# A change to a kernel

A Trainium2 kernel in raw Bass for eight cores. Each change is traced through the code before it is run; then its result is given, and at the end why.

## The inputs

From the reference program:

~~~python
D_MODEL = 1024
BATCH = 8
SEQ = 2048
DEPTH = 1
MEM_LEN = 256
ROPE_THETA = 500000.0
EPS = 1e-6
NEG = -1e30
Q_BLOCK = 128
N_BRANCH = 3
BRANCH_WIDTH = 512
A_HEADS = 8
A_HEAD_DIM = 64
A_ROT = A_HEAD_DIM // 4
IDX_HEADS = 8
IDX_DIM = 64
TOPK_MAX = 256
B_HEADS = 8
B_NOPE = 64
B_ROPE = 32
B_VDIM = 64
B_QK = B_NOPE + B_ROPE
B_Q_RANK = 384
B_KV_RANK = 256
M_HEADS = 4
M_HEAD_DIM = 128
SPLITS = (
    A_HEADS * A_HEAD_DIM,
    A_HEADS * A_HEAD_DIM,
    A_HEADS * A_HEAD_DIM,
    IDX_HEADS * IDX_DIM,
    IDX_DIM,
    IDX_HEADS,
    BRANCH_WIDTH,
    B_Q_RANK,
    B_KV_RANK,
    B_ROPE,
    BRANCH_WIDTH,
    M_HEADS * M_HEAD_DIM,
    BRANCH_WIDTH,
    N_BRANCH * D_MODEL,
)
D_IN = (4 * A_HEADS * A_HEAD_DIM + IDX_DIM + IDX_HEADS + BRANCH_WIDTH
        + B_Q_RANK + B_KV_RANK + B_ROPE + BRANCH_WIDTH
        + M_HEADS * M_HEAD_DIM + BRANCH_WIDTH + N_BRANCH * D_MODEL)
def setup_inputs(seed: int = 0) -> dict:
    key = jax.random.key(seed)
    ks = jax.random.split(key, 24)
    f32 = jnp.float32
    def w(k, shape, fan_in):
        return jax.random.normal(k, shape, f32) * (fan_in ** -0.5)
    def gain(k, shape):
        return 1.0 + 0.02 * jax.random.normal(k, shape, f32)
    x = jax.random.normal(ks[0], (BATCH, SEQ, D_MODEL), f32)
    mem = jax.random.normal(ks[1], (BATCH, MEM_LEN, D_MODEL), f32)
    offsets = jax.random.randint(ks[2], (BATCH, 1), 0, 4096, dtype=jnp.int32)
    positions = offsets + jnp.arange(SEQ, dtype=jnp.int32)[None, :]
    return {
        "x": x,
        "mem": mem,
        "positions": positions,
        "g_norm": gain(ks[3], (DEPTH, D_MODEL)),
        "w_in": w(ks[4], (DEPTH, D_MODEL, D_IN), D_MODEL),
        "g_qn_a": gain(ks[5], (DEPTH, A_HEAD_DIM)),
        "g_kn_a": gain(ks[6], (DEPTH, A_HEAD_DIM)),
        "g_cq": gain(ks[7], (DEPTH, B_Q_RANK)),
        "g_ckv": gain(ks[8], (DEPTH, B_KV_RANK)),
        "w_uq": w(ks[9], (DEPTH, B_Q_RANK, B_HEADS * B_QK), B_Q_RANK),
        "w_ukv": w(ks[10], (DEPTH, B_KV_RANK, B_HEADS * (B_NOPE + B_VDIM)), B_KV_RANK),
        "g_qn_b": gain(ks[11], (DEPTH, B_QK)),
        "g_kn_b": gain(ks[12], (DEPTH, B_QK)),
        "g_mem": gain(ks[13], (DEPTH, D_MODEL)),
        "w_mem_kv": w(ks[14], (DEPTH, D_MODEL, 2 * M_HEADS * M_HEAD_DIM), D_MODEL),
        "g_qn_m": gain(ks[15], (DEPTH, M_HEAD_DIM)),
        "g_kn_m": gain(ks[16], (DEPTH, M_HEAD_DIM)),
        "w_branch": w(ks[17], (DEPTH, N_BRANCH, BRANCH_WIDTH, D_MODEL), BRANCH_WIDTH),
        "w_out": w(ks[18], (DEPTH, D_MODEL, D_MODEL), D_MODEL),
    }
~~~

## The kernel

This version passes the check below. Parts that the changes do not touch are left out, as marked.

~~~python
from contextlib import ExitStack
import numpy as np
import concourse.bass as bass
import concourse.mybir as mybir
from concourse.alu_op_type import AluOpType as ALU
from concourse.bass_utils import run_bass_kernel_spmd
F32 = mybir.dt.float32
BF16 = mybir.dt.bfloat16
I32 = mybir.dt.int32
AF = mybir.ActivationFunctionType
AX = mybir.AxisListType
S = 2048
D = 1024
NT = 16
# ... lines 15 to 24 left out
def build_program():
# ... lines 26 to 41 left out
    pe, act, dve, pool, sp = nc.tensor, nc.scalar, nc.vector, nc.gpsimd, nc.sync
    with ExitStack() as es:
        uniq = [0]
        def sbt(stack, name, shape, dt):
            uniq[0] += 1
            return stack.enter_context(nc.sbuf_tensor("sb%d_%s" % (uniq[0], name), list(shape), dt))
        def ring(stack, name, shape, dt, n):
            return [sbt(stack, name, shape, dt) for _ in range(n)]
        def sig(name):
            return Sig(nc, es, name)
        pairs = [es.enter_context(nc.psum_tensor("bank%d" % k, [128, 2, 512], F32)) for k in range(4)]
# ... lines 53 to 60 left out
        def weave(parts):
            left = [[lo, k, gen, lo, hi] for k, (gen, lo, hi) in enumerate(parts)]
            while left:
                part = min(left, key=lambda p: (p[0], p[1]))
# ... lines 65 to 69 left out
        def run(*stages):
            for name in ("sp", "pool", "pe", "act", "dve"):
                weave([(gens[name], lo, hi) for gens, leave, lo, hi in stages if name in gens])
            for gens, leave, lo, hi in stages:
                leave()
            barrier()
        gk = sbt(es, "gk", [128, 27], F32)
        gh = sbt(es, "gh", [128, 96], F32)
        identb = sbt(es, "identb", [128, 128], BF16)
# ... lines 79 to 94 left out
        pl = sig("pool_own")
        def pl_inc(inst):
            inst.then_inc(pl.s, 1)
            pl.b += 1
            return pl.b
        def ac_inc(inst):
            inst.then_inc(ac.s, 1)
            ac.b += 1
            return ac.b
# ... lines 104 to 109 stand in the diff
                    sp.dma_start(out=t[:], in_=d_[:, :]).then_inc(const_ld[k].s, 16)
                yield 0.01
            def dve_const():
                dve.wait_ge(const_ld[0].s, 16)
                dve.tensor_copy(out=identb[:], in_=cstf[:, 0:128]).then_inc(ident_ready.s, 1)
                dve.memset(epst[:], EPS).then_inc(ident_ready.s, 1)
                yield 0.05
                dve.tensor_scalar(out=cbig[:], in0=cstf[:, 128:256], scalar1=BIG, scalar2=None, op0=ALU.mult)
                dve.tensor_copy(out=tri01[:], in_=cstf[:, 280:408])
# ... lines 119 to 121 left out
                n = dv_inc(dve.tensor_copy(out=posf[:], in_=posi[:]))
                yield 0.1
                dve.wait_ge(dv.s, n)
                n = dv_inc(dve.tensor_tensor(out=u_t[:], in0=posf[:].unsqueeze(2).to_broadcast([128, NT, 24]),
                                             in1=invf.unsqueeze(1).to_broadcast([128, NT, 24]), op=ALU.mult))
                for k, shift in enumerate((0.0, 0.25)):
# ... lines 128 to 134 left out
                    n = dv_inc(dve.tensor_copy(out=ki_t[:], in_=vk))
                    yield at + 0.1
                    dve.wait_ge(dv.s, n)
                    n = dv_inc(dve.tensor_copy(out=kf_t[:], in_=ki_t[:]))
                    yield at + 0.15
                    dve.wait_ge(dv.s, n)
                    n = dv_inc(dve.tensor_tensor(out=vk, in0=vk, in1=kf_t[:], op=ALU.subtract))
                    yield at + 0.2
                    dve.wait_ge(dv.s, n)
                    n = dv_inc(dve.tensor_scalar(out=m1_t[:], in0=vk, scalar1=0.5, scalar2=None, op0=ALU.is_gt))
                    yield at + 0.25
                    dve.wait_ge(dv.s, n)
                    n = dv_inc(dve.tensor_tensor(out=vk, in0=vk, in1=m1_t[:], op=ALU.subtract))
                    yield at + 0.3
                    dve.wait_ge(dv.s, n)
                    n = dv_inc(dve.tensor_scalar(out=m1_t[:], in0=vk, scalar1=-0.5, scalar2=None, op0=ALU.is_lt))
                    yield at + 0.35
                    dve.wait_ge(dv.s, n)
# ... lines 153 to 166 stand in the diff
        wb = ring(es, "wb", [128, 8, 512], BF16, 2)
        stg_ld = [sig("stg_ld0"), sig("stg_ld1")]
        stg_free = [sig("stg_free0"), sig("stg_free1")]
        w_ready = [sig("w_ready0"), sig("w_ready1")]
        w_free = [sig("w_free0"), sig("w_free1")]
        W = {"ki": (win_d, C_KI, 72, GK_NORM, 0), "qi": (win_d, C_QI, 512, GK_NORM, 1), "va": (win_d, C_VA, 512, GK_NORM, 0),
             "za": (win_d, C_ZA, 512, GK_NORM, 1), "ka": (win_d, C_KA, 512, GK_NORM, 0), "qa": (win_d, C_QA, 512, GK_NORM, 1),
# ... lines 174 to 177 left out
        for n_ in W:
            W_USE[n_] = sum(1 for m_ in W_USE if W[m_][4] == W[n_][4]) + 1
# ... lines 180 to 182 left out
        def load_stage(names, blocks=()):
            todo = []
            for name in names:
                src, c0, ncols, gain, k = W[name]
                for s0 in range(0, ncols, 128):
                    n = min(128, ncols - s0)
                    todo.append((src[0:1024, c0 + s0:c0 + s0 + n], 8, n, wb[k][:, 0:8, s0:s0 + n], gain,
                                 w_ready[k] if s0 + n == ncols else None, (w_free[k], W_USE[name] - 1) if s0 == 0 and W_USE[name] > 1 else None))
            todo += list(blocks)
            use_of = []
            for _ in todo:
                k = chunk_no[0] % 2
                chunk_no[0] += 1
                stg_loads[k] += 1
                use_of.append((k, stg_uses[k], stg_loads[k]))
                stg_uses[k] += 1
            def sp_load():
                for m, (src_ap, kch, n, dst_ap, gain, ready, after) in enumerate(todo):
                    k, use, loads = use_of[m]
                    if use > 0:
                        sp.wait_ge(stg_free[k].s, use)
                    sp.dma_start(out=stg[k][:, 0:kch, 0:n], in_=src_ap.rearrange("(kc p) n -> p kc n", p=128)).then_inc(stg_ld[k].s, 16)
                    yield (m + 1) / len(todo)
            def pool_load():
                for m, (src_ap, kch, n, dst_ap, gain, ready, after) in enumerate(todo):
                    k, use, loads = use_of[m]
                    if after is not None:
                        pool.wait_ge(after[0].s, after[1])
                    pool.wait_ge(stg_ld[k].s, 16 * loads)
                    if gain is None:
                        pool.tensor_copy(out=dst_ap, in_=stg[k][:, 0:kch, 0:n]).then_inc(stg_free[k].s, 1)
                    else:
                        pool.tensor_tensor(out=dst_ap, in0=stg[k][:, 0:kch, 0:n], in1=gain[:, 0:kch].unsqueeze(2).to_broadcast([128, kch, n]),
                                           op=ALU.mult).then_inc(stg_free[k].s, 1)
                    if ready is not None:
                        pool.wait_ge(stg_free[k].s, use + 1)
                        pool.sem_inc(ready.s, 1)
                    yield (m + 1) / len(todo)
            return {"sp": sp_load(), "pool": pool_load()}, lambda: None
        def pe_weight(name):
            k = W[name][4]
            pe.wait_ge(w_ready[k].s, W_USE[name])
            return wb[k]
        def pe_weight_done(name):
            pe.drain().then_inc(w_free[W[name][4]].s, 1)
        def pe_mm(ps_ap, lhs_of, rhs_of, kch):
            for kc in range(kch):
                inst = pe.matmul(ps_ap, lhsT=lhs_of(kc), rhs=rhs_of(kc), start=(kc == 0), stop=(kc == kch - 1))
# ... lines 231 to 257 stand in the diff
                    u = t - 3
                    if u >= 0:
# ... lines 260 to 290 stand in the diff
                    yield (t + 1) / (N + 3)
            def dve_rows():
                for t in range(N + 3):
                    v = t - 2
                    if 0 <= v < N:
# ... lines 296 to 304 stand in the diff
                    yield (t + 1) / (N + 3)
            return {"sp": sp_rows(), "pe": pe_rows(), "act": act_rows(), "dve": dve_rows()}, lambda: None
        tb_own = sig("tb_own")
        def pool_tables(Ct, St, f0, half, gain):
            cosv = COS[:, :, f0:f0 + half]
            sinv = SIN[:, :, f0:f0 + half]
            C4 = Ct[:].rearrange("p i (a d) -> p i a d", a=2)
            if gain is None:
                pool.tensor_copy(out=C4, in_=cosv.unsqueeze(2).to_broadcast([128, NT, 2, half]))
                pool.tensor_copy(out=St[:, :, half:2 * half], in_=sinv)
                inst = pool.tensor_scalar(out=St[:, :, 0:half], in0=sinv, scalar1=-1.0, scalar2=None, op0=ALU.mult)
                inst.then_inc(tb_own.s, 1)
                tb_own.b += 1
                return
            g1 = gain[:, 0:half].unsqueeze(1).to_broadcast([128, NT, half])
            g2 = gain[:, half:2 * half].unsqueeze(1).to_broadcast([128, NT, half])
            pool.tensor_tensor(out=C4[:, :, 0, :], in0=cosv, in1=g1, op=ALU.mult)
            pool.tensor_tensor(out=C4[:, :, 1, :], in0=cosv, in1=g2, op=ALU.mult)
            pool.tensor_tensor(out=St[:, :, half:2 * half], in0=sinv, in1=g1, op=ALU.mult)
            pool.tensor_tensor(out=St[:, :, 0:half], in0=sinv, in1=g2, op=ALU.mult).then_inc(tb_own.s, 1)
            tb_own.b += 1
            pool.wait_ge(tb_own.s, tb_own.b)
            pool.tensor_scalar(out=St[:, :, 0:half], in0=St[:, :, 0:half], scalar1=-1.0, scalar2=None, op0=ALU.mult).then_inc(tb_own.s, 1)
            tb_own.b += 1
        def tables_stage(items):
            def pool_make():
                for k, it in enumerate(items):
                    pool_tables(*it)
                    yield (k + 1) / len(items)
            return {"pool": pool_make()}, lambda: None
        kx_x = sig("kx_x")
        kx_bf = sig("kx_bf")
# ... lines 337 to 385 stand in the diff
                    n = dv_inc(dve.tensor_tensor(out=m2[t % 2][:, :, 8:16], in0=X[:, :, 0:8], in1=SI[:, i0:i0 + 2, 8:16], op=ALU.mult))
# ... lines 387 to 398 stand in the diff
        lh_rs = sig("lh_rs")
        lh_raw = sig("lh_raw")
        lh_free = sig("lh_free")
        lh_rot = sig("lh_rot")
        lh_tr = sig("lh_tr")
        lh_out = sig("lh_out")
        def heads_stage(st, name, X, srcT, N, H, d, rot, factor, dstT, gcol):
            hb = ring(st, "lhhb", [128, 2, 512], BF16, 2)
            sq = ring(st, "lhsq", [128, 2 * H, d], F32, 2) if factor is None else None
            ss = ring(st, "lhss", [128, 2 * H], F32, 2) if factor is None else None
            rs = ring(st, "lhrs", [128, 2 * H], F32, 2) if factor is None else None
            rw = rot[2] if rot is not None else 0
            rf = ring(st, "lhrf", [128, 2 * H, rw], F32, 2) if rot is not None else None
            m1 = ring(st, "lhm1", [128, 2 * H, rw], F32, 2) if rot is not None else None
            m2 = ring(st, "lhm2", [128, 2 * H, rw], F32, 2) if rot is not None else None
# ... lines 414 to 416 left out
            nx = len(X)
            def heads(ap):
                return ap.rearrange("p a (h d) -> p (a h) d", h=H)
# ... lines 420 to 444 left out
            def act_heads():
                for t in range(L):
                    if t < N and factor is None:
# ... lines 448 to 450 left out
                        act.activation(out=sq[t % 2][:], in_=heads(X[t % nx][:]), func=AF.Square).then_inc(lh_sq.s, 1)
                    u = t - 2
                    if 0 <= u < N:
                        act.wait_ge(lh_tr.s, lo[lh_tr] + u + 1)
                        src = pairs[2][:].rearrange("p a (b t) -> p (a b) t", b=2)
                        dst = dstT[:, 0:4, u * 256:(u + 1) * 256]
                        if gcol is None:
                            act.activation(out=dst, in_=src, func=AF.Copy).then_inc(lh_out.s, 1)
                        else:
                            act.activation(out=dst, in_=src, func=AF.Identity, scale=gcol).then_inc(lh_out.s, 1)
                    if t < N and factor is None:
# ... lines 462 to 466 left out
                        act.activation(out=rs[t % 2][:], in_=rs[t % 2][:], func=AF.Exp, scale=-0.5).then_inc(lh_rs.s, 1)
                    yield (t + 1) / L
            def dve_heads():
                for t in range(L):
                    v = t - 1
                    if 0 <= v < N:
# ... lines 473 to 481 left out
                        if rot is not None:
                            if v >= 2:
                                dve.wait_ge(lh_rot.s, lo[lh_rot] + v - 1)
                            dve.tensor_tensor(out=rf[v % 2][:], in0=x3[:, :, 0:rw], in1=f.unsqueeze(2).to_broadcast([128, 2 * H, rw]), op=ALU.mult).then_inc(lh_raw.s, 1)
                        dve.tensor_tensor(out=heads(hb[v % 2][:])[:, :, rw:d], in0=x3[:, :, rw:d], in1=f.unsqueeze(2).to_broadcast([128, 2 * H, d - rw]), op=ALU.mult).then_inc(lh_free.s, 1)
                    if t < N and factor is None:
                        dve.wait_ge(lh_sq.s, lo[lh_sq] + t + 1)
                        dve.tensor_reduce(out=ss[t % 2][:], in_=sq[t % 2][:], axis=AX.X, op=ALU.add).then_inc(lh_ss.s, 1)
                    yield (t + 1) / L
            def pool_heads():
                C, S_, _ = rot
                half = rw // 2
                pool.wait_ge(tb_own.s, tb_own.b)
                for t in range(L):
                    v = t - 1
                    if 0 <= v < N:
# ... lines 498 to 500 left out
                        S1 = S_[:, 2 * v:2 * v + 2, 0:half].unsqueeze(2).to_broadcast([128, 2, H, half])
                        S2 = S_[:, 2 * v:2 * v + 2, half:rw].unsqueeze(2).to_broadcast([128, 2, H, half])
# ... lines 503 to 507 left out
                        pool.wait_ge(pl.s, n)
                        pool.tensor_tensor(out=heads(hb[v % 2][:])[:, :, 0:rw], in0=m1[v % 2][:], in1=m2[v % 2][:], op=ALU.add).then_inc(lh_rot.s, 1)
# ... lines 510 to 528 left out
        def plain_stage(items):
# ... lines 530 to 533 left out
            def pe_plain():
                for n, (it, u, first, last) in enumerate(units):
# ... lines 536 to 539 left out
                    if it[0] == "silu":
                        b, t = u // 4, u % 4
                        pe_mm(pairs[3][:, n % 2, :], lambda kc: w[:, kc, b * 128:(b + 1) * 128], lambda kc: hT[:, kc, t * 512:(t + 1) * 512], 8).then_inc(vg_mm.s, 1)
                    else:
                        pe_mm(pairs[3][:, n % 2, :], lambda kc: it[2][:, kc, u * 128:(u + 1) * 128], lambda kc: w[:, kc, 0:512], 8).then_inc(vg_mm.s, 1)
# ... lines 545 to 547 left out
            def act_plain():
                for n, (it, u, first, last) in enumerate(units):
# ... lines 550 to 553 left out
                    else:
                        act.activation(out=it[4](u), in_=pairs[3][:, n % 2, :], func=AF.Copy).then_inc(vg_out.s, 1)
# ... lines 556 to 569 left out
        def attention_stage(st, steps, pe_score_pass, pe_value_pass, span_of, scale, mask_of, yTn):
# ... lines 571 to 574 left out
            N = len(steps)
# ... lines 576 to 586 left out
            def pe_values(n):
                k = block_of[n]
                if masked[n]:
                    pe.wait_ge(at_m.s, b_m + sum(masked[:n + 1]))
# ... lines 591 to 604 left out
            def act_attention():
                for n in range(N + LAG + 1):
                    if n < N:
# ... lines 608 to 611 left out
                        act.activation(out=pT[n % NP][:, :, lo:hi], in_=pairs[n % 2][:, :, lo:hi], func=AF.Exp, scale=float(scale)).then_inc(at_p.s, 1)
                    m = n - LAG - 1
                    if m >= 0 and m == last[block_of[m]]:
# ... lines 615 to 620 left out
                        act.activation(out=rec[k % 2][:], in_=lnd[k % 2][:], func=AF.Exp, scale=-1.0).then_inc(at_r.s, 1)
                    yield (n + 1) / L
            def dve_attention():
                for n in range(N + LAG + 1):
                    if n < N and masked[n]:
                        mask, lo, hi = mask_of(steps[n])
                        dve.wait_ge(at_p.s, b_p + n + 1)
                        dve.tensor_tensor(out=pT[n % NP][:, :, lo:hi], in0=pT[n % NP][:, :, lo:hi],
                                          in1=mask.unsqueeze(1).to_broadcast([128, 2, hi - lo]), op=ALU.mult).then_inc(at_m.s, 1)
# ... lines 630 to 670 left out
                lo, hi = causal_span(step)
                for h in range(2):
                    pe.matmul(po[h * 64:(h + 1) * 64, 0, lo:hi], lhsT=vals[:, j, 2 * b + h, :], rhs=p_[:, h, lo:hi], start=start, stop=stop, skip_group_check=True)
                for h in range(2):
                    inst = pe.matmul(po[h * 64:(h + 1) * 64, 1, lo:hi], lhsT=ones[:, 0:64], rhs=p_[:, h, lo:hi], start=start, stop=stop, skip_group_check=True)
                return inst
            return value_pass
# ... lines 678 to 695 stand in the diff
        es_va = ExitStack()
        qiT = sbt(es_va, "qiT", [128, 4, S], BF16)
        vau = qiT[:].rearrange("p b (i h d) -> p (b i) h d", h=8, d=64)
        es_mask = ExitStack()
        maskT = sbt(es_mask, "maskT", [128, 40 * 512], BF16)
        def mask_at(j, i):
            o_ = mt_off[i // 4] + j * 512 + (i % 4) * 128
            return maskT[:, o_:o_ + 128]
        with ExitStack() as pi:
            kiT = sbt(pi, "kiT", [128, 1, S], BF16)
            bst = sbt(pi, "bst", [128, 14, 4, 6], F32)
            wabs = bst[:].rearrange("p a b c -> p (a b c)")[:, 0:NT * 8].rearrange("p (i h) -> p i h", h=8)
            wsgn = sbt(pi, "wsgn", [128, NT, 8], F32)
            with ExitStack() as pk:
# ... lines 710 to 717 stand in the diff
            AGRP = [(15, 12), (14, 13, 11)]
            ACOL = [(9, 11), (11, 14)]
            VGRP = list(range(2, 11))
            row_off = {i: sum((x + 1) * 128 for x in range(2, i)) for i in TILES}
            irow_all = sbt(pi, "irow", [128, row_off[15] + 2048], F32)
            scr = sbt(pi, "scr", [128, 6784], BF16)
            NR = 4
# ... lines 725 to 728 left out
            mv = sbt(pi, "bmv", [128, 14, 2], F32)
            sd = sbt(pi, "bsd", [128, 14], F32)
            mid = sbt(pi, "bmid", [128, 14], F32)
            low = sbt(pi, "blow", [128, 14], F32)
            stp = sbt(pi, "bstp", [128, 14], F32)
            goal = sbt(pi, "bgoal", [128, 14], F32)
            bctr = sbt(pi, "bctr", [128, 14], F32)
            bwid = sbt(pi, "bwid", [128, 14], F32)
# ... lines 737 to 756 left out
            NS = 4 * NB
# ... lines 758 to 762 left out
            on_act = [(4 * (n + 1)) // 7 > (4 * n) // 7 for n in range(NS)]
            LAGI = 3
            LI = NS + LAGI + 3
            def wait_relu(e, n):
                if on_act[n]:
                    e.wait_ge(ix_ra.s, sum(on_act[:n + 1]))
                else:
                    e.wait_ge(ix_rd.s, n + 1 - sum(on_act[:n + 1]))
# ... lines 771 to 821 left out
            def act_index():
                for n in range(NS + LAGI + 1):
# ... lines 824 to 830 left out
                    if m >= 0 and m % 4 == 3:
# ... lines 832 to 834 left out
                        act.activation(out=row(i)[:, k0:k0 + width(b)], in_=pairs[3][:, b % 2, 0:width(b)], func=AF.Copy).then_inc(ix_row.s, 1)
# ... lines 836 to 861 left out
            def act_deviation():
# ... lines 863 to 866 left out
                act.activation(out=sd[:], in_=sd[:], func=AF.Exp, scale=0.5).then_inc(ix_sd.s, 1)
# ... lines 868 to 876 left out
            def act_search():
                m = 0
                for k in range(NBIS):
                    yield (k + 2) / (NBIS + 3)
                    for g in range(2):
                        if k > 0:
                            act.wait_ge(ix_mid[g].s, k)
                        for i in AGRP[g]:
# ... lines 885 to 887 left out
                            act.activation(out=ja[m % 2][:, 0:(i + 1) * 128], in_=row(i), func=AF.Sign, bias=mid[:, c:c + 1], scale=-1.0, accum_out=cnt[:, c:c + 1]).then_inc(ix_cnt.s, 1)
                            m += 1
            def pool_search():
                n = 0
                for k in range(NBIS):
                    for g in range(2):
# ... lines 894 to 897 left out
                        pool.wait_ge(pl.s, n)
                        n = pl_inc(pool.tensor_scalar(out=hit[:, a:b], in0=hit[:, a:b], scalar1=0.0, scalar2=None, op0=ALU.is_le))
                        pool.wait_ge(pl.s, n)
                        n = pl_inc(pool.tensor_tensor(out=hit[:, a:b], in0=hit[:, a:b], in1=stp[:, a:b], op=ALU.mult))
                        pool.wait_ge(pl.s, n)
                        pool.tensor_tensor(out=mid[:, a:b], in0=hit[:, a:b], in1=low[:, a:b], op=ALU.add).then_inc(ix_mid[g].s, 1)
                        if k < NBIS - 1:
                            n = pl_inc(pool.tensor_scalar(out=stp[:, a:b], in0=stp[:, a:b], scalar1=0.5, scalar2=None, op0=ALU.mult))
                            pool.wait_ge(pl.s, n)
                            n = pl_inc(pool.tensor_scalar(out=hit[:, a:b], in0=stp[:, a:b], scalar1=-0.5 if k < NBIS - 2 else -1.0, scalar2=None, op0=ALU.mult))
                            pool.wait_ge(pl.s, n)
                            pool.wait_ge(ix_mid[g].s, k + 1)
                            n = pl_inc(pool.tensor_tensor(out=low[:, a:b], in0=hit[:, a:b], in1=mid[:, a:b], op=ALU.add))
                            pool.wait_ge(pl.s, n)
# ... lines 912 to 953 left out
            def take_quad(e, n):
# ... lines 955 to 957 left out
                dst = maskT[:, mt_off[i // 4] + j0 * 512:mt_off[i // 4] + (j0 + nb) * 512].rearrange("p (j q) -> p j q", j=nb)[:, :, (i % 4) * 128:(i % 4) * 128 + 128]
                src = banks[n % 4][:, 0:nb * 128].rearrange("p (j q) -> p j q", j=nb)
                e.wait_ge(ix_tr.s, n + 1)
                if e is act:
                    act.activation(out=dst, in_=src, func=AF.Copy).then_inc(ixT_act.s, 1)
                else:
                    dve.tensor_copy(out=dst, in_=src).then_inc(ixT_dve.s, 1)
# ... lines 965 to 1019 left out
        def latent_stage(st, cqT, ckvT, krope):
            sq = ring(st, "cxsq", [128, 384], BF16, 2)
            rb = ring(st, "cxrb", [128, 640], BF16, 2)
            ss = sbt(st, "cxss", [128, 2, NT], F32)
            rs = sbt(st, "cxrs", [128, 2, NT], F32)
            L = NT + 4
            def pe_latent():
                wq = pe_weight("cq")
                wk = pe_weight("ckv")
                for t in range(L):
                    if t < NT:
# ... lines 1031 to 1033 left out
                        pe_mm(pairs[t % 3][:, 1, 0:288], lambda kc: hT[:, kc, t * 128:(t + 1) * 128], lambda kc: wk[:, kc, 0:288], 8).then_inc(cx_x.s, 1)
# ... lines 1035 to 1045 left out
            def act_latent():
                for t in range(L):
                    if t < NT:
                        X = pairs[t % 3]
# ... lines 1050 to 1058 left out
                        act.activation(out=rs[:, :, t], in_=rs[:, :, t], func=AF.Exp, scale=-0.5).then_inc(cx_rs.s, 1)
                    yield (t + 1) / L
            def dve_latent():
                for t in range(L):
                    v = t - 1
                    if 0 <= v < NT:
                        X = pairs[v % 3]
# ... lines 1066 to 1069 left out
                        dve.tensor_scalar(out=rb[v % 2][:, 384:640], in0=X[:, 1, 0:256], scalar1=rs[:, 1, v:v + 1], scalar2=None, op0=ALU.mult).then_inc(cx_bf.s, 1)
# ... lines 1071 to 1091 left out
        def latent_heads_stage(st, srcT, w, kch, keys, dstT, gcol, tab, krg, krss, vals):
            hb = ring(st, "bhhb", [128, 8, 96], BF16, 2)
            sd = 64 if keys else 96
            sq = ring(st, "bhsq", [128, 8, sd], F32, 2)
            ss = ring(st, "bhss", [128, 8], F32, 2)
            rs = ring(st, "bhrs", [128, 8], F32, 2)
            rf = None if keys else ring(st, "bhrf", [128, 8, 32], F32, 2)
            m1 = None if keys else ring(st, "bhm1", [128, 8, 32], F32, 2)
            m2 = None if keys else ring(st, "bhm2", [128, 8, 32], F32, 2)
# ... lines 1101 to 1104 left out
            def evac_on_act(u):
                return (u * n_act) // 16 < ((u + 1) * n_act) // 16
            def pe_latent_heads():
                for t in range(L):
                    if t < NT:
# ... lines 1110 to 1114 left out
                        pe_mm(pairs[t % 2][:, 1, 0:NW], lambda kc: srcT[:, kc, t * 128:(t + 1) * 128], lambda kc: w[:, kc, 512:512 + NW], kch).then_inc(bh_x.s, 1)
# ... lines 1116 to 1130 left out
            def act_latent_heads():
                for t in range(L):
                    if t < NT:
                        X = pairs[t % 2]
# ... lines 1135 to 1139 left out
                        act.activation(out=sq[t % 2][:, :, 0:64], in_=X[:, 0, :].rearrange("p (h d) -> p h d", h=8), func=AF.Square).then_inc(bh_sq.s, 1)
                        if keys:
                            act.activation(out=vals[:, t, :, :], in_=X[:, 1, :].rearrange("p (h d) -> p h d", h=8), func=AF.Copy).then_inc(bh_v.s, 1)
                    u = t - 2
                    if 0 <= u < NT and evac_on_act(u):
                        act.wait_ge(bh_tr.s, lo[bh_tr] + u + 1)
                        act.activation(out=dstT[0:96, :, u * 128:(u + 1) * 128], in_=pairs[2][0:96, :, :].rearrange("p a (b t) -> p (a b) t", t=128), func=AF.Identity,
                                       scale=gcol[0:96, :]).then_inc(bh_outa.s, 1)
                    if t < NT:
# ... lines 1149 to 1155 left out
                        act.activation(out=rs[t % 2][:], in_=rs[t % 2][:], func=AF.Exp, scale=-0.5).then_inc(bh_rs.s, 1)
                    yield (t + 1) / L
            def dve_latent_heads():
                for t in range(L):
                    v = t - 1
                    if 0 <= v < NT:
                        X = pairs[v % 2]
# ... lines 1163 to 1170 left out
                        else:
                            if v >= 2:
                                dve.wait_ge(bh_rot.s, lo[bh_rot] + v - 1)
                            dve.tensor_tensor(out=rf[v % 2][:], in0=X[:, 1, 0:256].rearrange("p (h d) -> p h d", h=8), in1=f.to_broadcast([128, 8, 32]), op=ALU.mult).then_inc(bh_raw.s, 1)
                        dve.tensor_tensor(out=hb[v % 2][:, :, 0:64], in0=X[:, 0, :].rearrange("p (h d) -> p h d", h=8), in1=f.to_broadcast([128, 8, 64]), op=ALU.mult).then_inc(bh_free.s, 1)
# ... lines 1176 to 1184 left out
            def pool_latent_heads():
                C, S_ = tab
# ... lines 1187 to 1224 left out
        def memory_stage(st, hb, sq):
            ss = sbt(st, "mkss", [128, 8], F32)
            rs = sbt(st, "mkrs", [128, 8], F32)
            X = pairs[3]
# ... lines 1229 to 1276 left out
        with ExitStack() as pb:
# ... lines 1278 to 1280 left out
            with ExitStack() as pl_:
# ... lines 1282 to 1286 left out
                pk = ExitStack()
# ... lines 1288 to 1368 left out
        for half in range(2):
# ... lines 1370 to 1391 left out
        with ExitStack() as pf:
# ... lines 1393 to 1432 left out
            def dve_merge():
                own = {}
                for m, (dc, tc, n) in enumerate(units):
# ... lines 1436 to 1440 left out
                    dst = macc[u_ % 2] if n == 0 else tmp[n - 1]
# ... lines 1442 to 1485 left out
def _host_consts():
# ... lines 1487 to 1493 left out
    invf = (np.concatenate([fa, fb]).astype(np.float64) / (2 * np.pi)).astype(np.float32)
    c01t = np.where(q <= k, 1.0, 0.0).astype(np.float32)
    cst = np.concatenate([ident, cb, np.broadcast_to(invf[None, :], (128, 24)), c01t], axis=1)
    return np.ascontiguousarray(cst, dtype=np.float32)
def kernel(x, mem, positions, g_norm, w_in, g_qn_a, g_kn_a, g_cq, g_ckv, w_uq, w_ukv,
# ... lines 1499 to 1507 left out
    def pair_rows(g):
        return np.tile(np.concatenate([one[:16], g[16:64]]), 2)
# ... lines 1510 to 1531 left out
~~~

## The check

Each version is built for the chip and then run in the instruction-level simulator with its race detector on. The run must end, and the outputs must be finite and agree with the reference within bounds. A version can fail by a data race, a semaphore race, a deadlock, NaN or inf, wrong values, a read of memory that it has not written, or a refusal by the build. The simulator fills memory that was never written with NaN and refuses most reads of bytes that still belong to an earlier tile. The race detector takes semaphore waits and drains, with what follows from them, as order. Queue order serves between TensorE's matmuls and transposes, except in the row-tile case below; on another engine it does not order a compute instruction's write after an earlier compute instruction's read, whatever the distance. It also counts as data races, when nothing orders them, two engines on one PSUM bank and 32-partition quadrant, reads included; two matmuls from different row tiles of one tiling mode into one bank and quadrant; and two Pool instructions in which different Q7 cores both read or both write the same 16 partitions, the cores being counted from each operand's start partition. A wait on an engine's compute instruction covers its earlier compute instructions. Most reads of SBUF or PSUM bytes last written under another tensor's name are refused, padding included.

## Change 1, to the kernel above

~~~diff
--- before.py
+++ after.py
@@ -104,6 +104,7 @@
         const_ld = [sig("const_ld%d" % k) for k in range(4)]
         ident_ready = sig("ident_ready")
         turn_ready = sig("turn_ready")
+        trig_ready = sig("trig_ready")
         def const_stage():
             def sp_const():
                 for k, (t, d_) in enumerate(((cstf, cst_d), (gk, gk_d), (posi, pos_d), (gh, gh_d))):
@@ -153,14 +154,15 @@
                     dve.tensor_tensor(out=vk, in0=vk, in1=m1_t[:], op=ALU.add).then_inc(turn_ready.s, 1)
             def act_const():
                 act.wait_ge(ident_ready.s, 2)
-                yield 1.01
+                yield 0.95
                 for k, dst in enumerate((SIN, COS)):
                     act.wait_ge(turn_ready.s, k + 1)
-                    act.activation(out=dst[:], in_=v_t[:, k, :, :], func=AF.Sin, scale=float(2 * np.pi * (1 - 1e-6)))
+                    act.activation(out=dst[:], in_=v_t[:, k, :, :], func=AF.Sin, scale=float(2 * np.pi * (1 - 1e-6))).then_inc(trig_ready.s, 1)
                 act.wait_ge(const_ld[1].s, 16)
                 act.wait_ge(const_ld[3].s, 16)
             def pool_const():
                 pool.wait_ge(const_ld[1].s, 16)
+                pool.wait_ge(trig_ready.s, 2)
                 yield 0.01
             return {"sp": sp_const(), "dve": dve_const(), "act": act_const(), "pool": pool_const()}, lambda: None
         stg = ring(es, "stg", [128, 8, 128], F32, 2)
@@ -231,27 +233,33 @@
             return inst
         hT = sbt(es, "hT", [128, 8, S], BF16)
         memT = sbt(es, "memT", [128, 8, 256], BF16)
-        rx_ld = [sig("rx_ld%d" % k) for k in range(4)]
+        rx_ld = [sig("rx_ld%d" % k) for k in range(6)]
         rx_rs = sig("rx_rs")
         rx_bf = sig("rx_bf")
         rx_tr = sig("rx_tr")
         rx_act = sig("rx_act")
         rx_dve = sig("rx_dve")
+        NX = 6
+        def evac_on_act(u):
+            return u % 3 == 0
+        def wait_hT(e, i):
+            k = sum(evac_on_act(x) for x in range(i + 1))
+            e.wait_ge(rx_act.s, k)
+            if i + 1 > k:
+                e.wait_ge(rx_dve.s, i + 1 - k)
         def rows_stage(st):
-            xin = ring(st, "xin", [128, D], F32, 4)
+            xin = ring(st, "xin", [128, D], F32, NX)
             sq = ring(st, "sq", [128, D], BF16, 2)
             rb = ring(st, "rb", [128, D], BF16, 3)
             ss = sbt(st, "ss", [128, 18], F32)
             rs = sbt(st, "rs", [128, 18], F32)
             N = 18
-            def on_act(t):
-                return t % 4 == 0
             def sp_rows():
                 for t in range(N):
-                    if t >= 4:
-                        sp.wait_ge(rx_bf.s, t - 3)
+                    if t >= NX:
+                        sp.wait_ge(rx_bf.s, t - NX + 1)
                     src = x_d[t * 128:(t + 1) * 128, :] if t < NT else mem_d[(t - NT) * 128:(t - NT + 1) * 128, :]
-                    sp.dma_start(out=xin[t % 4][:], in_=src).then_inc(rx_ld[t % 4].s, 16)
+                    sp.dma_start(out=xin[t % NX][:], in_=src).then_inc(rx_ld[t % NX].s, 16)
                     yield (t + 1) / (N + 3)
             def pe_rows():
                 for t in range(N + 3):
@@ -260,31 +268,28 @@
                         if u == 0:
                             pe.wait_ge(ident_ready.s, 2)
                         pe.wait_ge(rx_bf.s, u + 1)
-                        if u >= 3:
-                            if on_act(u - 3):
-                                pe.wait_ge(rx_act.s, (u - 3) // 4 + 1)
-                            else:
-                                pe.wait_ge(rx_dve.s, u - 2 - ((u - 3) // 4 + 1))
+                        if u >= 2:
+                            wait_hT(pe, u - 2)
                         for b in range(8):
-                            inst = pe.matmul(pairs[u % 3][:, b // 4, (b % 4) * 128:(b % 4 + 1) * 128], lhsT=rb[u % 3][:, b * 128:(b + 1) * 128], rhs=identb[:, :], start=True, stop=True)
+                            inst = pe.matmul(pairs[2 + u % 2][:, b // 4, (b % 4) * 128:(b % 4 + 1) * 128], lhsT=rb[u % 3][:, b * 128:(b + 1) * 128], rhs=identb[:, :], start=True, stop=True)
                         inst.then_inc(rx_tr.s, 1)
                     yield (t + 1) / (N + 3)
             def evac_views(u):
-                src = pairs[u % 3][:].rearrange("p a (b t) -> p (a b) t", t=128)
+                src = pairs[2 + u % 2][:].rearrange("p a (b t) -> p (a b) t", t=128)
                 dst = hT[:, :, u * 128:(u + 1) * 128] if u < NT else memT[:, :, (u - NT) * 128:(u - NT + 1) * 128]
                 return dst, src
             def act_rows():
                 for t in range(N + 3):
                     if t < N:
-                        act.wait_ge(rx_ld[t % 4].s, 16 * (t // 4 + 1))
-                        n = ac_inc(act.activation(out=sq[t % 2][:], in_=xin[t % 4][:], func=AF.Square, accum_out=ss[:, t:t + 1]))
+                        act.wait_ge(rx_ld[t % NX].s, 16 * (t // NX + 1))
+                        n = ac_inc(act.activation(out=sq[t % 2][:], in_=xin[t % NX][:], func=AF.Square, accum_out=ss[:, t:t + 1]))
                         if t % 2 == 1:
                             act.wait_ge(ac.s, n)
                             n = ac_inc(act.activation(out=rs[:, t - 1:t + 1], in_=ss[:, t - 1:t + 1], func=AF.Ln, bias=epst[:], scale=1.0 / D))
                             act.wait_ge(ac.s, n)
                             act.activation(out=rs[:, t - 1:t + 1], in_=rs[:, t - 1:t + 1], func=AF.Exp, scale=-0.5).then_inc(rx_rs.s, 1)
                     u = t - 3
-                    if u >= 0 and on_act(u):
+                    if u >= 0 and evac_on_act(u):
                         act.wait_ge(rx_tr.s, u + 1)
                         dst, src = evac_views(u)
                         act.activation(out=dst, in_=src, func=AF.Copy).then_inc(rx_act.s, 1)
@@ -296,9 +301,9 @@
                         dve.wait_ge(rx_rs.s, v // 2 + 1)
                         if v >= 3:
                             dve.wait_ge(rx_tr.s, v - 2)
-                        dve.tensor_scalar(out=rb[v % 3][:], in0=xin[v % 4][:], scalar1=rs[:, v:v + 1], scalar2=None, op0=ALU.mult).then_inc(rx_bf.s, 1)
+                        dve.tensor_scalar(out=rb[v % 3][:], in0=xin[v % NX][:], scalar1=rs[:, v:v + 1], scalar2=None, op0=ALU.mult).then_inc(rx_bf.s, 1)
                     u = t - 3
-                    if u >= 0 and not on_act(u):
+                    if u >= 0 and not evac_on_act(u):
                         dve.wait_ge(rx_tr.s, u + 1)
                         dst, src = evac_views(u)
                         dve.tensor_copy(out=dst, in_=src).then_inc(rx_dve.s, 1)
@@ -337,49 +342,48 @@
         kx_tr = sig("kx_tr")
         kx_out = sig("kx_out")
         kx_w = sig("kx_w")
+        kx_abs = sig("kx_abs")
         def index_keys_stage(st, CI, SI, kiT, wall, wabs, wsgn):
             hb = ring(st, "kxhb", [128, 2, 2, 64], BF16, 2)
             m1 = ring(st, "kxm1", [128, 2, 16], F32, 2)
             m2 = ring(st, "kxm2", [128, 2, 16], F32, 2)
             N = NT // 2
+            bank = pairs[1][:, 1, :]
+            X = bank[:, 0:144].rearrange("p (a c) -> p a c", a=2)
+            T = bank[:, 256:512]
             def pe_keys():
                 w = pe_weight("ki")
-                for t in range(N + 2):
-                    if t < N:
-                        if t >= 2:
-                            pe.wait_ge(kx_bf.s, t - 1)
-                        for a in range(2):
-                            i = 2 * t + a
-                            inst = pe_mm(pairs[t % 2][:, a, 0:72], lambda kc: hT[:, kc, i * 128:(i + 1) * 128], lambda kc: w[:, kc, 0:72], 8)
-                        inst.then_inc(kx_x.s, 1)
-                    u = t - 1
-                    if 0 <= u < N:
-                        pe.wait_ge(kx_bf.s, u + 1)
-                        if u >= 2:
-                            pe.wait_ge(kx_out.s, u - 1)
-                        for a in range(2):
-                            inst = pe.matmul(pairs[2][:, u % 2, a * 128:(a + 1) * 128], lhsT=hb[u % 2][:, a, :, :].rearrange("p a d -> p (a d)"), rhs=identb[:, :], start=True, stop=True)
-                        inst.then_inc(kx_tr.s, 1)
-                    yield (t + 1) / (N + 2)
+                for t in range(N):
+                    wait_hT(pe, 2 * t + 1)
+                    if t >= 1:
+                        pe.wait_ge(kx_out.s, t)
+                    for a in range(2):
+                        i = 2 * t + a
+                        inst = pe_mm(X[:, a, :], lambda kc: hT[:, kc, i * 128:(i + 1) * 128], lambda kc: w[:, kc, 0:72], 8)
+                    inst.then_inc(kx_x.s, 1)
+                    yield (t + 0.5) / (N + 1)
+                    pe.wait_ge(kx_bf.s, t + 1)
+                    for a in range(2):
+                        inst = pe.matmul(T[:, a * 128:(a + 1) * 128], lhsT=hb[t % 2][:, a, :, :].rearrange("p a d -> p (a d)"), rhs=identb[:, :], start=True, stop=True)
+                    inst.then_inc(kx_tr.s, 1)
+                    yield (t + 1) / (N + 1)
                 pe_weight_done("ki")
             def act_keys():
-                for t in range(N + 2):
-                    u = t - 1
-                    if 0 <= u < N:
-                        act.wait_ge(kx_tr.s, u + 1)
-                        act.activation(out=kiT[:, 0, u * 256:(u + 1) * 256], in_=pairs[2][:, u % 2, 0:256], func=AF.Copy).then_inc(kx_out.s, 1)
-                    yield (t + 1) / (N + 2)
-                act.wait_ge(kx_bf.s, N)
-                act.activation(out=wabs, in_=wall, func=AF.Abs, scale=float(64 ** -0.5 * 8 ** -0.5))
+                for t in range(N):
+                    act.wait_ge(kx_w.s, t + 1)
+                    act.activation(out=wabs[:, 2 * t:2 * t + 2, :], in_=wall[:, 2 * t:2 * t + 2, :], func=AF.Abs, scale=float(64 ** -0.5 * 8 ** -0.5)).then_inc(kx_abs.s, 1)
+                    yield (t + 0.5) / (N + 1)
+                    act.wait_ge(kx_tr.s, t + 1)
+                    act.activation(out=kiT[:, 0, t * 256:(t + 1) * 256], in_=T, func=AF.Copy).then_inc(kx_out.s, 1)
+                    yield (t + 1) / (N + 1)
             def dve_keys():
                 dve.wait_ge(tb_own.s, tb_own.b)
                 for t in range(N):
-                    X = pairs[t % 2]
                     i0 = 2 * t
                     dve.wait_ge(kx_x.s, t + 1)
                     if t >= 2:
                         dve.wait_ge(kx_tr.s, t - 1)
-                    dve.tensor_copy(out=wall[:, i0:i0 + 2, :], in_=X[:, :, 64:72])
+                    dve.tensor_copy(out=wall[:, i0:i0 + 2, :], in_=X[:, :, 64:72]).then_inc(kx_w.s, 1)
                     dve.tensor_copy(out=hb[t % 2][:, :, :, 16:64], in_=X[:, :, 16:64].unsqueeze(2).to_broadcast([128, 2, 2, 48]))
                     dve.tensor_tensor(out=m1[t % 2][:], in0=X[:, :, 0:16], in1=CI[:, i0:i0 + 2, :], op=ALU.mult)
                     dve.tensor_tensor(out=m2[t % 2][:, :, 0:8], in0=X[:, :, 8:16], in1=SI[:, i0:i0 + 2, 0:8], op=ALU.mult)
@@ -387,12 +391,96 @@
                     dve.wait_ge(dv.s, n)
                     dve.tensor_tensor(out=hb[t % 2][:, :, :, 0:16], in0=m1[t % 2][:].unsqueeze(2).to_broadcast([128, 2, 2, 16]),
                                       in1=m2[t % 2][:].unsqueeze(2).to_broadcast([128, 2, 2, 16]), op=ALU.add).then_inc(kx_bf.s, 1)
-                    yield (t + 1) / (N + 2)
+                    yield (t + 1) / (N + 1)
                 dve.wait_ge(kx_bf.s, N)
                 n = dv_inc(dve.tensor_scalar(out=wsgn, in0=wall, scalar1=0.0, scalar2=2.0, op0=ALU.is_ge, op1=ALU.mult))
                 dve.wait_ge(dv.s, n)
                 dve.tensor_scalar(out=wsgn, in0=wsgn, scalar1=-1.0, scalar2=None, op0=ALU.add)
             return {"pe": pe_keys(), "act": act_keys(), "dve": dve_keys()}, lambda: None
+        iq_x = sig("iq_x")
+        iq_raw = sig("iq_raw")
+        iq_free = sig("iq_free")
+        iq_rot = sig("iq_rot")
+        iq_tr = sig("iq_tr")
+        iq_out = sig("iq_out")
+        def index_queries_stage(st, CI, SI, wabs, qiT):
+            hb = ring(st, "iqhb", [128, 2, 512], BF16, 2)
+            rf = ring(st, "iqrf", [128, 2, 8, 16], F32, 2)
+            m1 = ring(st, "iqm1", [128, 2, 8, 16], F32, 2)
+            m2 = ring(st, "iqm2", [128, 2, 8, 16], F32, 2)
+            N = NT // 2
+            X = pairs[0]
+            T = pairs[1][:, 0, :]
+            def heads(ap):
+                return ap.rearrange("p a (h d) -> p a h d", h=8)
+            def pe_queries():
+                w = pe_weight("qi")
+                for t in range(N + 1):
+                    if t < N:
+                        wait_hT(pe, 2 * t + 1)
+                        if t >= 1:
+                            pe.wait_ge(iq_free.s, t)
+                        for a in range(2):
+                            i = 2 * t + a
+                            inst = pe_mm(X[:, a, :], lambda kc: hT[:, kc, i * 128:(i + 1) * 128], lambda kc: w[:, kc, 0:512], 8)
+                        inst.then_inc(iq_x.s, 1)
+                    yield (t + 0.4) / (N + 1)
+                    u = t - 1
+                    if u >= 0:
+                        pe.wait_ge(iq_free.s, u + 1)
+                        pe.wait_ge(iq_rot.s, u + 1)
+                        for half in range(2):
+                            k = 2 * u + half
+                            if k >= 1:
+                                pe.wait_ge(iq_out.s, k)
+                            for b in range(2):
+                                for a in range(2):
+                                    inst = pe.matmul(T[:, b * 256 + a * 128:b * 256 + (a + 1) * 128], lhsT=hb[u % 2][:, a, (2 * half + b) * 128:(2 * half + b + 1) * 128],
+                                                     rhs=identb[:, :], start=True, stop=True)
+                            inst.then_inc(iq_tr.s, 1)
+                            yield (t + 0.7 + 0.3 * half) / (N + 1)
+                pe_weight_done("qi")
+            def act_queries():
+                for t in range(1, N + 1):
+                    u = t - 1
+                    for half in range(2):
+                        yield (t + 0.4 + 0.3 * half) / (N + 1)
+                        act.wait_ge(iq_tr.s, 2 * u + half + 1)
+                        act.activation(out=qiT[:, 2 * half:2 * half + 2, u * 256:(u + 1) * 256], in_=T.rearrange("p (b t) -> p b t", b=2), func=AF.Copy).then_inc(iq_out.s, 1)
+            def dve_queries():
+                for v in range(N):
+                    f = wabs[:, 2 * v:2 * v + 2, :].unsqueeze(3)
+                    x4 = heads(X[:])
+                    dve.wait_ge(kx_abs.s, v + 1)
+                    dve.wait_ge(iq_x.s, v + 1)
+                    if v >= 2:
+                        dve.wait_ge(iq_tr.s, 2 * (v - 1))
+                        dve.wait_ge(iq_rot.s, v - 1)
+                    for a in range(2):
+                        inst = dve.tensor_tensor(out=rf[v % 2][:, a, :, :], in0=x4[:, a, :, 0:16], in1=f[:, a, :, :].to_broadcast([128, 8, 16]), op=ALU.mult)
+                    inst.then_inc(iq_raw.s, 1)
+                    for a in range(2):
+                        inst = dve.tensor_tensor(out=heads(hb[v % 2][:])[:, a, :, 16:64], in0=x4[:, a, :, 16:64], in1=f[:, a, :, :].to_broadcast([128, 8, 48]), op=ALU.mult)
+                    inst.then_inc(iq_free.s, 1)
+                    yield (v + 1) / (N + 1)
+            def pool_queries():
+                pool.wait_ge(tb_own.s, tb_own.b)
+                for v in range(N):
+                    C = CI[:, 2 * v:2 * v + 2, :].unsqueeze(2).to_broadcast([128, 2, 8, 16])
+                    S1 = SI[:, 2 * v:2 * v + 2, 0:8].unsqueeze(2).to_broadcast([128, 2, 8, 8])
+                    S2 = SI[:, 2 * v:2 * v + 2, 8:16].unsqueeze(2).to_broadcast([128, 2, 8, 8])
+                    pool.wait_ge(iq_raw.s, v + 1)
+                    pool.tensor_tensor(out=m1[v % 2][:], in0=rf[v % 2][:], in1=C, op=ALU.mult)
+                    pool.tensor_tensor(out=m2[v % 2][:, :, :, 0:8], in0=rf[v % 2][:, :, :, 8:16], in1=S1, op=ALU.mult)
+                    n = pl_inc(pool.tensor_tensor(out=m2[v % 2][:, :, :, 8:16], in0=rf[v % 2][:, :, :, 0:8], in1=S2, op=ALU.mult))
+                    if v >= 2:
+                        pool.wait_ge(iq_tr.s, 2 * (v - 1))
+                    pool.wait_ge(pl.s, n)
+                    for a in range(2):
+                        inst = pool.tensor_tensor(out=heads(hb[v % 2][:])[:, a, :, 0:16], in0=m1[v % 2][:, a, :, :], in1=m2[v % 2][:, a, :, :], op=ALU.add)
+                    inst.then_inc(iq_rot.s, 1)
+                    yield (v + 1) / (N + 1)
+            return {"pe": pe_queries(), "act": act_queries(), "dve": dve_queries(), "pool": pool_queries()}, lambda: None
         lh_x = sig("lh_x")
         lh_sq = sig("lh_sq")
         lh_ss = sig("lh_ss")
@@ -678,18 +766,6 @@
         def part(stage, lo=0.0, hi=1.0):
             gens, leave = stage
             return gens, leave, lo, hi
-        rx0 = ExitStack()
-        cstf = sbt(rx0, "cstf", [128, 408], F32)
-        posi = sbt(rx0, "posi", [128, NT], I32)
-        invf = cstf[:, 256:280]
-        posf = sbt(rx0, "posf", [128, NT], F32)
-        u_t = sbt(rx0, "rp_u", [128, NT, 24], F32)
-        v_t = sbt(rx0, "rp_v", [128, 2, NT, 24], F32)
-        ki_t = sbt(rx0, "rp_ki", [128, NT, 24], I32)
-        kf_t = sbt(rx0, "rp_kf", [128, NT, 24], F32)
-        m1_t = sbt(rx0, "rp_m1", [128, NT, 24], F32)
-        run(part(const_stage()), part(rows_stage(rx0)), part(load_stage(["ki", "qi"]), 0.3, 1.0))
-        rx0.close()
         yT = [None, None, None]
         yT[0] = sbt(es, "yT0", [128, 4, S], BF16)
         mt_off = {c: sum(4 * x + 4 for x in range(c)) * 512 for c in range(4)}
@@ -710,8 +786,18 @@
                 CI = sbt(pk, "CI", [128, NT, 16], F32)
                 SI = sbt(pk, "SI", [128, NT, 16], F32)
                 wall = sbt(pk, "wall", [128, NT, 8], F32)
-                run(part(tables_stage([(CI, SI, 0, 8, None)]), -1.0, -0.5), part(index_keys_stage(pk, CI, SI, kiT, wall[:], wabs, wsgn[:])))
-                run(part(heads_stage(pk, "qi", [pairs[0], pairs[1], pairs[3]], hT, NT // 2, 8, 64, (CI, SI, 16), wabs, qiT, None)))
+                cstf = sbt(pk, "cstf", [128, 408], F32)
+                posi = sbt(pk, "posi", [128, NT], I32)
+                invf = cstf[:, 256:280]
+                posf = sbt(pk, "posf", [128, NT], F32)
+                u_t = sbt(pk, "rp_u", [128, NT, 24], F32)
+                v_t = sbt(pk, "rp_v", [128, 2, NT, 24], F32)
+                ki_t = sbt(pk, "rp_ki", [128, NT, 24], I32)
+                kf_t = sbt(pk, "rp_kf", [128, NT, 24], F32)
+                m1_t = sbt(pk, "rp_m1", [128, NT, 24], F32)
+                run(part(const_stage(), -1.0, 0.02), part(rows_stage(pk), 0.0, 0.85), part(tables_stage([(CI, SI, 0, 8, None)]), 0.03, 0.04),
+                    part(load_stage(["ki", "qi"]), 0.05, 0.3), part(index_keys_stage(pk, CI, SI, kiT, wall[:], wabs, wsgn[:]), 0.23, 0.98),
+                    part(index_queries_stage(pk, CI, SI, wabs, qiT), 0.25, 1.0))
             TILES = list(range(2, NT))
             COL = {i: i - 2 for i in range(2, 11)}
             COL.update({15: 9, 12: 10, 14: 11, 13: 12, 11: 13})
~~~

### Trace

1. Hunks in order.
- `const_stage`: `trig_ready` is added, incremented by both Sin activations and waited at 2 by Pool; ACT's yield goes from 1.01 to 0.95.
- `rows_stage`: `xin` ring grows from 4 to 6, `rx_ld` likewise; PSUM moves from `pairs[u % 3]` to `pairs[2 + u % 2]`; ACT evacuates u%3==0; `wait_hT` is new.
- `index_keys_stage`: `X` (columns 0:144) and `T` (256:512) share bank `pairs[1][:, 1, :]`; `kx_w` and `kx_abs` carry `wall` and `wabs`.
- `index_queries_stage` replaces the `heads_stage` call: `pairs[0]`, `pairs[1][:, 0, :]`, six `iq_*` semaphores, rings hb/rf/m1/m2.
- `rx0` goes; its buffers move into `pk`, and one `run` holds all six stages.

2. Constants. All four SP loads are emitted near position -1. ACT yields 0.95, which maps to -1 + 1.02*0.95 = -0.031, ahead of ACT rows at 0.0. Can ACT block DVE there? ACT waits `turn_ready` from `dve_const`, and DVE rows do nothing before v=0 at t=2, position 2*0.85/21 = 0.081, well above the part's end of 0.02. The printed part of `dve_const` waits only on loads and itself; a few of its lines are left out. Pool then meets `trig_ready` 2 and builds CI/SI at 0.03. Both Sins are ACT increments, so 2 means both are written.

3. Pool order. `load_stage(["ki", "qi"])` has 1 + 4 chunks, starting at 0.05, 0.10, 0.15, 0.20, 0.25. `pool_queries` also starts at 0.25 and waits `iq_raw` 1, which needs PE's `qi` weight, which needs chunk 4. Would queries come first? The key is `(p[0], p[1])` and load has the lower index; in floats 0.3-0.05 rounds to 0.25, times 0.8 is 0.2, and 0.05+0.2 rounds to 0.25. So, with linear mapping, it is an exact tie and load goes first. The update line of `weave` is left out.

4. Rows. SP at t=6 waits `rx_bf` 1: DVE has read `xin[0]`, and that op waited `rx_rs` 1, behind ACT's squares 0 and 1. At t=17 it waits 12, i.e. v=11, slot 5. PE at u=2 waits `wait_hT(0)`: k=1, no DVE term; u=3: k=1, DVE 1; u=17: i=15, k=6, DVE 10. The counts match u%3==0. Each pair is rewritten only after its evacuation two trips back, so both banks are free. `sq[t%2]` is safe because odd t waits `ac`.

5. Keys. Does the shared bank collide? t=0: PE writes X, `kx_x` 1; DVE does all X reads, ending in `kx_bf` 1; PE writes T after `kx_bf` 1; ACT reads T after `kx_tr` 1; PE's X at t=1 waits `kx_out` 1. PE, DVE, PE, ACT alternate through t=7, so no pair overlaps. Groups: each 8-matmul X group finishes before the next `start`; clearing bits keeps data, as the Trainium skill's PSUM page says. DVE's rewrite of `m1[0]` at t=2 follows `kx_tr` 1, which followed `kx_bf` 1, its reader.

6. `wabs`. DVE's `wall` copy increments `kx_w`; ACT takes Abs of that slice and increments `kx_abs`; DVE queries wait `kx_abs` v+1. The final `wsgn` waits `kx_bf` N, covering every `wall` write. `wabs` is a view of `bst` on both sides, one name.

7. Queries, buffers. PE X at t waits `iq_free` t; that op follows the rf reads of X. hb at v>=2 waits `iq_tr` 2(v-1): v=2 needs 2, both halves of u=0; v=7 needs 12, u=5. DVE's rf waits `iq_rot` v-1. Pool's m1 at v=2 has no direct wait on its own read at v=0; is it a write after read? `iq_raw` 3 comes from DVE after DVE met `iq_rot` 1, the add that reads m1, so it is ordered. Pool's hb add also waits `iq_tr`. T: half k waits `iq_out` k. PE reads hb after `iq_free` and `iq_rot`, both column parts.

8. Queries, shapes and values. T columns b*256 + a*128 hold block 2*half+b, token 128a; ACT stores [128,2,256] into `qiT` blocks 2*half and +1, tokens 256u on. The rotation uses SI 0:8 against rf 8:16 and SI 8:16 against rf 0:8, as the keys do. Three free dimensions on Pool match the kept table code's `[128, NT, 2, half]`; Pool touches only SBUF, and each DVE op has one PSUM input.

9. Queue interleaving. Rows step t sits at 0.0405t; keys X at 0.23+0.0833t and T at 0.2717+0.0833t; query matmul 0 at 0.25, 1 at 0.2833 (t=0 has no second yield), t>=2 at 0.25+0.0833t. Does PE wait for something emitted later elsewhere? Keys X at t needs evacuation 2t+1 at 0.162+0.081t, earlier for every t: 0.162<0.23, last 0.729<0.813. Query matmul 1 needs hT 3 (step 6, 0.243) and `iq_free` 1 (DVE at 0.25); both precede. DVE query v needs `kx_abs` at 0.23+0.0833v and a matmul no later than itself. ACT's copies sit at 0.3667 and 0.3917 for u=0, equal to PE's halves, and PE's half 1 needs only the copy at 0.3667. At equal positions the chain runs PE, DVE, ACT, so no cycle forms.

10. SP. Load chunk 2 waits `stg_free[0]` 1, given by Pool chunk 0, which depends only on staging and tables. It cannot hold up the rows for ever.

11. Space. New peak: moved constants 10,976, xin 24,576, sq 4,096, rb 6,144, ss/rs 144, keys rings 1,536, queries rings 10,240, CI/SI/wall 2,560: 60,272 bytes. yT0, qiT, maskT, kiT, bst, wsgn add 79,680; hT, memT, wb, stg 61,440: 201,392 plus small constants. The later irow (68,096) and scr (13,568) over the same base already make 222,784 in the passing kernel, so this fits. Ten semaphores are added; the total cannot be formed.

12. Ranking. No fault was found. The riskiest accesses are the shared keys bank, closed by `pe.wait_ge(kx_out.s, t)` and `pe.wait_ge(kx_bf.s, t + 1)`, and the Pool tie at 0.25, closed by list order. The forecast is a pass; the residue lies in left-out lines.

Verdict before the run: it passes the check (chance of passing: 82 in 100).

### Result

The version passed the check.

## Why change 1 passed

A near version deadlocked:

~~~text
DeadlockException: Deadlock detected!
simulate(): machine quiescent with 5 timeline(s) still parked — deadlock:
  Core 0: ACT waits for DVE, DVE waits for ACT.
  Core 0: ACT is stuck at I-887 (EventSemaphore, just before kernel.py:374): kx_w (Sem135) is 4 and must be >= 5. DVE I-1109 (TensorCopy, kernel.py:386) would add 1, but comes 10 instructions after I-1099, where DVE is stuck; 3 more instructions would add to it.
  Core 0: DVE is stuck at I-1099 (EventSemaphore, just after kernel.py:309): kx_abs (Sem136) is 4 and must be >= 5. ACT I-888 (Activation, kernel.py:374) would add 1, but comes 1 instruction after I-887, where ACT is stuck; 3 more instructions would add to it.
[cut]
~~~

From that version to this one:

~~~diff
--- before.py
+++ after.py
@@ -362,10 +362,10 @@
                         inst = pe_mm(X[:, a, :], lambda kc: hT[:, kc, i * 128:(i + 1) * 128], lambda kc: w[:, kc, 0:72], 8)
                     inst.then_inc(kx_x.s, 1)
-                    yield (t + 0.5) / N
+                    yield (t + 0.5) / (N + 1)
                     pe.wait_ge(kx_bf.s, t + 1)
                     for a in range(2):
                         inst = pe.matmul(T[:, a * 128:(a + 1) * 128], lhsT=hb[t % 2][:, a, :, :].rearrange("p a d -> p (a d)"), rhs=identb[:, :], start=True, stop=True)
                     inst.then_inc(kx_tr.s, 1)
-                    yield (t + 1) / N
+                    yield (t + 1) / (N + 1)
                 pe_weight_done("ki")
             def act_keys():
@@ -373,8 +373,8 @@
                     act.wait_ge(kx_w.s, t + 1)
                     act.activation(out=wabs[:, 2 * t:2 * t + 2, :], in_=wall[:, 2 * t:2 * t + 2, :], func=AF.Abs, scale=float(64 ** -0.5 * 8 ** -0.5)).then_inc(kx_abs.s, 1)
-                    yield (t + 0.5) / N
+                    yield (t + 0.5) / (N + 1)
                     act.wait_ge(kx_tr.s, t + 1)
                     act.activation(out=kiT[:, 0, t * 256:(t + 1) * 256], in_=T, func=AF.Copy).then_inc(kx_out.s, 1)
-                    yield (t + 1) / N
+                    yield (t + 1) / (N + 1)
             def dve_keys():
                 dve.wait_ge(tb_own.s, tb_own.b)
@@ -392,5 +392,5 @@
                     dve.tensor_tensor(out=hb[t % 2][:, :, :, 0:16], in0=m1[t % 2][:].unsqueeze(2).to_broadcast([128, 2, 2, 16]),
                                       in1=m2[t % 2][:].unsqueeze(2).to_broadcast([128, 2, 2, 16]), op=ALU.add).then_inc(kx_bf.s, 1)
-                    yield (t + 1) / N
+                    yield (t + 1) / (N + 1)
                 dve.wait_ge(kx_bf.s, N)
                 n = dv_inc(dve.tensor_scalar(out=wsgn, in0=wall, scalar1=0.0, scalar2=2.0, op0=ALU.is_ge, op1=ALU.mult))
@@ -797,5 +797,5 @@
                 m1_t = sbt(pk, "rp_m1", [128, NT, 24], F32)
                 run(part(const_stage(), -1.0, 0.02), part(rows_stage(pk), 0.0, 0.85), part(tables_stage([(CI, SI, 0, 8, None)]), 0.03, 0.04),
-                    part(load_stage(["ki", "qi"]), 0.05, 0.3), part(index_keys_stage(pk, CI, SI, kiT, wall[:], wabs, wsgn[:]), 0.23, 0.95),
+                    part(load_stage(["ki", "qi"]), 0.05, 0.3), part(index_keys_stage(pk, CI, SI, kiT, wall[:], wabs, wsgn[:]), 0.23, 0.98),
                     part(index_queries_stage(pk, CI, SI, wabs, qiT), 0.25, 1.0))
             TILES = list(range(2, NT))
~~~

The riskiest point is the order in which `weave` puts keys and queries on DVE's single queue. Query v begins with `dve.wait_ge(kx_abs.s, v + 1)`. ACT raises `kx_abs` only after `kx_w`, which DVE's own keys trip v raises, so keys trip v must stand ahead of query v on DVE.

Here `yield (t + 1) / (N + 1)` with 0.23 to 0.98 spaces keys by 0.75/9. Queries over 0.25 to 1.0 also step by 0.75/9. Keys therefore lead by 0.02 at every trip: trip 4 at 0.5633 against 0.5833, trip 7 at 0.8133 against 0.8333.

In the near version, `/ N` over 0.23 to 0.95 gave keys a step of 0.09. The lead shrank from 0.02 to a tie at trip 3 (0.50). At trip 4 keys stood at 0.59, behind the query at 0.5833. The message shows this: `kx_w` and `kx_abs` are both 4 and must reach 5. DVE I-1099 is stuck, with its TensorCopy I-1109 ten instructions behind it, and ACT I-887 waits for that copy.

The rule, that a wait blocks whatever follows it on its engine, comes from the message. The positions come from the code, read as linear.

On a chip. No chip run of this version is shown, and a pass in the simulator leaves that open.

The trace in hindsight. Step 9 decided it: "DVE query v needs `kx_abs` at 0.23+0.0833v" sets keys 0.02 ahead of queries on every trip. Its positions recount correctly. Step 12 named the shared bank and the Pool tie as riskiest and did not name this order.

Step 8, "each DVE op has one PSUM input", holds for the queries, which that step treats: each of their DVE ops reads `X` from PSUM and `f` from SBUF.

Steps 3 and 9 rested on linear positions in `weave`, whose update line is left out. The pass settles the Pool tie at 0.25 and the semaphore count left open in step 11. That step's byte totals recount: 60,272, 201,392 and 222,784.

To carry over. When stages are interleaved on one queue by fractional positions and one stage waits on another through a second engine, compare both spacings at first, middle and last trip; a lead at the first trip alone can vanish if the steps differ.
